# A change to a kernel

A Trainium2 kernel in raw Bass. Each change is traced through the code before it is run; then its result is given, and at the end why.

## The inputs

From the reference program:

~~~python
D_MODEL = 1024
BATCH = 1
SEQ = 256
DEPTH = 2
DEC_BATCH = 8
DEC_SEQ = 8
PAST_LEN = 256
PAGE_SIZE = 128
MIX_WIDTH = D_MODEL
N_MIXERS = 4
GROUP_WIDTH = MIX_WIDTH // N_MIXERS
HEAD_DIM = 64
ATT_HEADS = GROUP_WIDTH // HEAD_DIM
MOBA_BLOCK = 256
MOBA_TOP_K = 3
QUERY_BLOCK = 128
POOL_WINDOWS = (2, 4, 8, 16)
POOL_GROUP = GROUP_WIDTH // len(POOL_WINDOWS)
POOL_HIST = max(POOL_WINDOWS) - 1
CONV_WIDTH = 31
CONV_HIST = CONV_WIDTH - 1
GMLP_CHUNK = 128
GMLP_HEADS = 4
GMLP_HEAD_DIM = GROUP_WIDTH // GMLP_HEADS
IN_COLS = 3 * GROUP_WIDTH + GROUP_WIDTH + 2 * GROUP_WIDTH + 2 * GROUP_WIDTH
FFN_DIM = ((8 * D_MODEL // 3 + 127) // 128) * 128
RMS_EPS = 1e-6
LN_EPS = 1e-5
kernel_name = 'hymba_moba_pool_conv_gmlp_step'
~~~

The reference program's inputs, by name, type and shape:

~~~text
x_prompt: float32 [1, 256, 1024]
x_sample: float32 [8, 8, 1024]
cache_k: float32 [2, 20, 128, 4, 64]
cache_v: float32 [2, 20, 128, 4, 64]
state_pool: float32 [2, 8, 15, 256]
state_conv: float32 [2, 8, 30, 256]
page_table: int32 [8, 2]
ffn1_norm: float32 [2, 1024]
ffn1_w_gate: float32 [2, 1024, 2816]
ffn1_w_up: float32 [2, 1024, 2816]
ffn1_w_down: float32 [2, 2816, 1024]
mix_norm: float32 [2, 1024]
w_in: float32 [2, 1024, 2048]
q_norm: float32 [2, 64]
k_norm: float32 [2, 64]
pool_w: float32 [2, 4, 64, 64]
pool_scale: float32 [2, 256]
conv_w: float32 [2, 31, 256]
conv_b: float32 [2, 256]
conv_ln_g: float32 [2, 256]
conv_ln_b: float32 [2, 256]
conv_pw: float32 [2, 256, 256]
gate_norm: float32 [2, 256]
spatial_w: float32 [2, 4, 128, 128]
spatial_b: float32 [2, 4, 128]
w_out: float32 [2, 1024, 1024]
ffn2_norm: float32 [2, 1024]
ffn2_w_gate: float32 [2, 1024, 2816]
ffn2_w_up: float32 [2, 1024, 2816]
ffn2_w_down: float32 [2, 2816, 1024]
~~~

## The kernel

This version passes the check below. Parts that the changes do not touch are left out, as marked.

~~~python
from contextlib import ExitStack
import concourse.bass as bass
from concourse import mybir
F32 = mybir.dt.float32
F32R = mybir.dt.float32r
I32 = mybir.dt.int32
ALU = mybir.AluOpType
ACT = mybir.ActivationFunctionType
AX = mybir.AxisListType
P = 128
DEPTH, D_MODEL, FFN = 2, 1024, 2816
SEQ, DEC_B, DEC_T = 256, 8, 8
NS = DEC_B * DEC_T
TOK = SEQ + NS
PAST, PAGE = 256, 128
PAGES = PAST // PAGE
HEADS, HEAD = 4, 64
KEYS = PAST + DEC_T
POOL_HIST, CONV_W, CONV_HIST = 15, 31, 30
RMS_EPS, LN_EPS = 1e-6, 1e-5
SCALE = HEAD ** -0.5
DT = D_MODEL // P
FT = FFN // P
GT = 2
IT_G, IT_D, IT_I, IT_O = FT // 2, DT, 4, 2
BASE_G1 = 0
BASE_D1 = BASE_G1 + IT_G
BASE_I = BASE_D1 + IT_D
BASE_O = BASE_I + IT_I
BASE_G2 = BASE_O + IT_O
BASE_D2 = BASE_G2 + IT_G
ITS = BASE_D2 + IT_D
W8_G1, W8_I, W8_O, W8_G2, W8_ROWS = 0, IT_G, IT_G + IT_I, IT_G + IT_I + IT_O, 2 * IT_G + IT_I + IT_O
W11_ROWS = 2 * IT_D
N8, N11 = 16 * P, 11 * P
HALVES8 = ((0, 8), (0, 8), (8, 8), (8, 8))
HALVES11 = ((0, 6), (0, 6), (6, 5), (6, 5))
# ... lines 38 to 44 left out
V_QG, V_KG, V_PS, V_CB, V_LG, V_LB, V_GG, V_CW = 0, 1, 2, 4, 6, 8, 10, 12
NV = V_CW + CONV_W * GT
# ... lines 47 to 49 left out
NC_ = sum(n for _, n in CONSTS)
SMALLS = 8
STATES = 11
class Signal:
    def __init__(self, sem, per_layer, head=0):
        self.sem, self.per, self.head = sem, per_layer, head
    def at(self, layer, k):
        return layer * self.per + (k + self.head)
def hybrid_decoder(nc, xT, w8, w11, gains, vecs, consts, pool_w, conv_pw, sp_wT, sp_b,
                   cache_kT, cache_v, conv_hist, pool_hist, pages,
                   yT, kT, vT, poolT, pool_sT, convT, conv_sT, gateT):
    ctx = ExitStack()
    with ctx:
        place = [16512]
        def sb(name, shape, dt=F32, at=None):
            n = 4
            for s in shape[1:]:
                n *= s
            offset = place[0] if at is None else at[0]
            t = nc.alloc_sbuf_tensor_at(name, shape, dt, offset=offset)
            end = offset + (n + 31) // 32 * 32
            if at is None:
                place[0] = end
                assert end <= 229344, (name, end)
            else:
# ... lines 75 to 82 stand in the diff
        mix_place = place[0]
        mix_hi = sb("mix_hi", [P, DT, TOK], F32R)
        mix_lo = sb("mix_lo", [P, DT, TOK], F32R)
        norm_region = [place[0], None]
        xg_hi = sb("xg_hi", [P, DT, TOK], F32R)
        xg_lo = sb("xg_lo", [P, DT, TOK], F32R)
        norm_region[1] = place[0]
# ... lines 90 to 93 left out
        cst = sb("cst", [P, NC_])
        gain = sb("gain", [P, (3 * DEPTH + 1) * DT])
        vec = sb("vec", [P, DEPTH * NV])
        page_row = sb("page_row", [1, DEC_B * PAGES], I32)
# ... lines 98 to 102 left out
        w_sps = sb("w_sps", [NS, HEADS, DEC_B, DEC_T])
        conv_in = sb("conv_in", [P, GT, CONV_HIST + SEQ + DEC_B * (CONV_HIST + DEC_T)])
        pool_in = sb("pool_in", [P, GT, POOL_HIST + SEQ + DEC_B * (POOL_HIST + DEC_T)])
# ... lines 106 to 108 left out
        sumsq = sb("sumsq", [P, TOK])
        square = sb("square", [P, 2, TOK])
        tmp = sb("tmp", [P, 8, TOK])
# ... lines 112 to 115 left out
        k_all = sb("k_all", [P, GT, DEC_B, KEYS], at=ffn_region)
        v_past = sb("v_past", [P, DEC_B * PAGES, GT * P], at=ffn_region)
# ... lines 118 to 131 left out
        win1 = sb("win1", [P, GT, POOL_HIST + SEQ + DEC_B * (POOL_HIST + DEC_T)],
                  at=[mix_place + 2 * TOK * 4, mix_place + 5 * TOK * 4])
        win2 = sb("win2", [P, GT, POOL_HIST + SEQ + DEC_B * (POOL_HIST + DEC_T)],
                  at=[mix_place + (DT + 2) * TOK * 4, mix_place + (DT + 5) * TOK * 4])
        pool_m = tmp[:, 6:8, :]
        z_a = tmp[:, 0:2, :]
        z_g = tmp[:, 2:4, :]
        qk_square = tmp[:, 4:8, :]
        qk_root = tmp[0:8, 2, :]
        gm_sq = tmp[:, 0:2, :]
        gm_root = tmp[:, 2, :]
        gated = tmp[:, 4:6, :]
        conv_sq = tmp[:, 0:2, :]
        conv_root = tmp[:, 3, :]
        at, views = 0, {}
        for name, n in CONSTS:
            views[name] = cst[:, at:at + n]
            at += n
        ident = views["ident"]
        bank = [ctx.enter_context(nc.psum_tensor(f"bank{i}", [P, 512], F32)) for i in range(8)]
        def sig(name, per_layer, head=0):
# ... lines 153 to 161 stand in the diff
        y_out = sig("y_out", 0)
        passed = sig("passed", 0)
        split_hi = sig("split_hi", 4 * ITS)
        split = sig("split", 4 * ITS, 4)
        slots = sig("slots", 4 * ITS, 4)
        taken = sig("taken", TILES, 4)
        xg_hi_ok = sig("xg_hi_ok", 3 * DT, DT)
        xg_lo_ok = sig("xg_lo_ok", 3 * DT, DT)
        squared = sig("squared", 3 * DT, DT)
        summed = sig("summed", 3 * (DT + 1), DT + 1)
# ... lines 172 to 182 left out
        batch_taps = sig("batch_taps", 2 * CONV_W)
# ... lines 184 to 239 left out
        def split_tokens(ap2d, width, hist):
            prompt = ap2d[:, 0:hist + SEQ]
            rows = ap2d[:, hist + SEQ:hist + SEQ + DEC_B * width].rearrange("p (b t) -> p b t", b=DEC_B)
            return prompt, rows
        def batch(ap2d):
            return ap2d.rearrange("p (b t) -> p b t", b=DEC_B)
        def hold(engine, sem, value):
            engine.wait_ge(sem, value)
            engine.sem_inc(passed.sem, 1)
        block = ctx.enter_context(nc.Block())
        @block.sync
        def _(sp):
# ... lines 252 to 263 stand in the diff
                for c in range(GT):
                    _, conv_rows = split_tokens(conv_in[:, c, :], CONV_HIST + DEC_T, CONV_HIST)
                    sp.dma_start(conv_rows[:, :, 0:CONV_HIST],
                                 conv_hist[one, c, :, :, :].rearrange("a p b t -> (a p) b t")).then_inc(small_in.sem, 16)
                    _, pool_rows = split_tokens(pool_in[:, c, :], POOL_HIST + DEC_T, POOL_HIST)
                    sp.dma_start(pool_rows[:, :, 0:POOL_HIST],
                                 pool_hist[one, c, :, :, :].rearrange("a p b t -> (a p) b t")).then_inc(small_in.sem, 16)
# ... lines 271 to 287 stand in the diff
                sp.dma_start(kT[layer, :, :, :].rearrange("l c p t -> p (l c) t"), qk[:, 1:4:2, :]).then_inc(states_out.sem, 16)
                sp.dma_start(vT[layer, :, :, :].rearrange("l c p t -> p (l c) t"), z_v[:, :, :]).then_inc(states_out.sem, 16)
                sp.dma_start(poolT[layer, :, :, :].rearrange("l c p t -> p (l c) t"), pool_in[:, :, SEQ:SEQ + POOL_HIST]).then_inc(states_out.sem, 16)
                sp.dma_start(convT[layer, :, :, :].rearrange("l c p t -> p (l c) t"), conv_in[:, :, SEQ:SEQ + CONV_HIST]).then_inc(states_out.sem, 16)
                sp.dma_start(gateT[layer, :, :, :].rearrange("l c p t -> p (l c) t"), z_w[:, :, SEQ:TOK]).then_inc(states_out.sem, 16)
                for c in range(GT):
                    _, rows = split_tokens(pool_in[:, c, :], POOL_HIST + DEC_T, POOL_HIST)
                    sp.dma_start(pool_sT[layer, c, :, :, :].rearrange("l p b t -> (l p) b t"), rows[:, :, DEC_T:]).then_inc(states_out.sem, 16)
                    _, rows = split_tokens(conv_in[:, c, :], CONV_HIST + DEC_T, CONV_HIST)
# ... lines 297 to 324 stand in the diff
            sp.wait_ge(states_out.sem, states_out.at(DEPTH, 0))
        @block.gpsimd
        def _(pool):
# ... lines 328 to 337 stand in the diff
                pool.wait_ge(taken.sem, taken.at(L, T_I + 11))
                pool.wait_ge(small_in.sem, small_in.at(L, 16 * SMALLS))
                steps = [0]
                def done(ins):
                    ins.then_inc(pool_step.sem, 1)
                    steps[0] += 1
                    hold(pool, pool_step.sem, pool_step.at(L, steps[0]))
                def add(dst, src, lanes, c, shift, lead):
                    done(pool.tensor_tensor(dst[lanes, c, lead:width], src[lanes, c, lead:width],
                                            src[lanes, c, lead - shift:width - shift], ALU.add))
                low, high, every = slice(0, 64), slice(64, P), slice(0, P)
                add(win1, pool_in, every, 0, 1, 1)
                add(win1, pool_in, every, 1, 1, 1)
                add(win2, pool_in, low, 0, 1, 1)
                add(win2, win1, high, 0, 2, 3)
                add(win2, win1, every, 1, 2, 3)
                add(win1, win2, every, 1, 4, 7)
                add(win2, win1, high, 1, 8, 15)
                done(pool.tensor_copy(win2[low, 1, 15:width], win1[low, 1, 15:width]))
                hold(pool, qk_ok.sem, qk_ok.at(L, 4))
                first = views["first"].rearrange("p (c t) -> p c t", c=GT)
                for c in range(GT):
                    _, mean_rows = split_tokens(win2[:, c, :], POOL_HIST + DEC_T, POOL_HIST)
# ... lines 361 to 364 left out
                done(pool.tensor_tensor(pool_m[:, :, 0:POOL_HIST + 1], win2[:, :, POOL_HIST:2 * POOL_HIST + 1], first, ALU.mult))
                done(pool.tensor_tensor(pool_m[:, :, 0:SEQ], pool_m[:, :, 0:SEQ],
                                        pool_in[:, :, POOL_HIST:POOL_HIST + SEQ], ALU.subtract))
                for c in range(GT):
                    _, rows = split_tokens(pool_in[:, c, :], POOL_HIST + DEC_T, POOL_HIST)
# ... lines 370 to 372 left out
                assert steps[0] + 1 == pool_step.per
            with pool.Fori(0, DEPTH) as L:
                with pool.Fori(0, IT_G) as i:
                    split_iteration(L, BASE_G1, i, HALVES8)
                with pool.Fori(0, IT_D) as i:
                    split_iteration(L, BASE_D1, i, HALVES11)
                with pool.Fori(0, IT_I) as i:
                    split_iteration(L, BASE_I, i, HALVES8)
                window_sums(L)
                with pool.Fori(0, IT_O) as i:
                    split_iteration(L, BASE_O, i, HALVES8)
                with pool.Fori(0, IT_G) as i:
                    split_iteration(L, BASE_G2, i, HALVES8)
                with pool.Fori(0, IT_D) as i:
                    split_iteration(L, BASE_D2, i, HALVES11)
# ... lines 388 to 394 stand in the diff
                    if before_k:
                        before_k(n, k)
                    hi, lo = w_hi[:, j, n * P:(n + 1) * P], w_lo[:, j, n * P:(n + 1) * P]
                    pe.matmul(out, hi, in_hi[:, k, :], start=first and n == 0, stop=False)
                    pe.matmul(out, hi, in_lo[:, k, :], start=False, stop=False)
                    end = n == len(k_tiles) - 1
                    mm = pe.matmul(out, lo, in_hi[:, k, :], start=False, stop=last and end)
                mm.then_inc(slots.sem, 1)
# ... lines 403 to 408 stand in the diff
                bank_free(L, i * 4 + (tile0 + j))
                ready = (lambda n, k: pe.wait_ge(xg_lo_ok.sem, L * xg_lo_ok.per + norm * DT + k + 1)) if first and j == 0 else None
                use_slot(L, base, i, j, bank[j][:, 0:TOK], range(8), xg_hi, xg_lo, True, True, ready)
                if first and j == 0:
                    sum_squares(L, norm)
            def columns(L, base, tile0, norm, i, first=False):
                for j in range(4):
                    column(L, base, tile0, norm, i, j, first)
            def down(L, base, tile0, ffn):
                with pe.Fori(0, IT_D // 2) as i2:
                    for e in range(2):
                        i = i2 * 2 + e
                        pe.wait_ge(taken.sem, L * taken.per + i + (tile0 - 2 + 1 + 4))
                        for j, ks in enumerate((range(0, 6), range(11, 17), range(6, 11), range(17, 22))):
                            pe.wait_ge(h_lo_ok.sem, h_lo_ok.at(L, ffn * FT + ks[-1] + 1))
                            use_slot(L, base, i, j, bank[4 + e][:, 0:TOK], ks, h_hi, h_lo, j == 0, j == 3)
            def gate_up(L, base, tile0, norm):
                columns(L, base, tile0, norm, 0, first=True)
                with pe.Fori(1, IT_G) as i:
                    columns(L, base, tile0, norm, i)
# ... lines 429 to 447 left out
            def value_rows(L):
# ... lines 449 to 454 left out
                pe.matmul(bank[1][0:NS, 256:288].rearrange("p (g t) -> p g t", g=HEADS), views["e8"][0:8, :],
                          w_sp[0:8, :, 0:DEC_T], start=True, stop=True).then_inc(sp_rep.sem, 1)
# ... lines 457 to 459 left out
            def batch_scores(L):
                pe.wait_ge(pads.sem, pads.at(L, 6))
                pe.wait_ge(kv_in.sem, kv_in.at(L, kv_in.per))
# ... lines 463 to 476 left out
            def conv_mean(L):
                pe.wait_ge(taps.sem, taps.at(L, taps.per))
                pe.wait_ge(batch_taps.sem, batch_taps.at(L, batch_taps.per))
# ... lines 480 to 556 left out
            def pool_map(L):
                pe.wait_ge(s_out_ok.sem, s_out_ok.at(L, 2))
                pe.wait_ge(pool_step.sem, pool_step.at(L, pool_step.per))
# ... lines 560 to 568 left out
            with pe.Fori(0, DEPTH) as L:
# ... lines 570 to 573 left out
                pe.wait_ge(small_in.sem, small_in.at(L, small_in.per))
# ... lines 575 to 588 left out
                column(L, BASE_I, T_I, 1, 3, 3)
# ... lines 590 to 599 left out
                with pe.Fori(0, IT_O) as i:
                    for j in range(4):
                        bank_free(L, i * 4 + (T_O + j))
                        counts = dict(MIX_ORDER)
                        ready = (lambda n, k: pe.wait_ge(mix_ok.sem, mix_ok.at(L, counts[k]))) if j == 0 else None
                        use_slot(L, BASE_O, i, j, bank[j][:, 0:TOK], [k for k, _ in MIX_ORDER], mix_hi, mix_lo, True, True, ready)
                gate_up(L, BASE_G2, T_G2, 2)
                down(L, BASE_D2, T_D2, 1)
        @block.scalar
        def _(act):
            act.sem_inc(states_out.sem, 16)
# ... lines 611 to 628 stand in the diff
            def round_h(L, i, m, ffn):
                hold(act, h_ok.sem, L * h_ok.per + i * 2 + (ffn * FT + m + 1))
                act.activation(h_hi[:, bass.ds(i * 2 + m, 1), :].rearrange("p a t -> p (a t)"), tmp[:, 6 + m, :],
                               ACT.Copy).then_inc(h_hi_ok.sem, 1)
            def gate_up(L, base, tile0, ffn):
                def step(i, base_next, i_next, halves):
                    for m in range(2):
                        round_slot(L, base_next, i_next, 2 * m, halves)
# ... lines 637 to 642 stand in the diff
            def norm_tile(L, tile0, norm, d, e):
                hold(act, taken.sem, L * taken.per + d + (tile0 + 1 + taken.head))
                norm_input(L * (3 * DT) + d + norm * DT, d, e, L * summed.per + d + norm * (DT + 1))
            def down(L, base, tile0, norm, last):
                def step(i, e):
# ... lines 648 to 653 stand in the diff
                step(DT - 2, 0)
                if not last:
                    for j in range(4):
                        round_slot(L, BASE_I, 0, j, HALVES8)
                norm_tile(L, tile0, norm, DT - 1, 1)
# ... lines 659 to 669 stand in the diff
                root_of_norm(L, 0)
# ... lines 671 to 681 stand in the diff
                    act.activation(qk_square[:, t, :], qk[:, t, :], ACT.Square).then_inc(qk_sq.sem, 1)
                round_slot(L, BASE_I, 3, 0, HALVES8)
                round_slot(L, BASE_I, 3, 1, HALVES8)
                act.wait_ge(qk_sum.sem, qk_sum.at(L, 1))
                act.activation(qk_root, bank[4][0:8, 0:TOK], ACT.Sqrt, bias=eps_rms[0:8, :], scale=1.0 / HEAD).then_inc(qk_rt.sem, 1)
                round_slot(L, BASE_I, 3, 2, HALVES8)
                round_slot(L, BASE_I, 3, 3, HALVES8)
# ... lines 689 to 693 left out
                for c in range(GT):
                    act.wait_ge(gelu_ok.sem, gelu_ok.at(L, c + 1))
                    act.activation(gm_sq[:, c, :], z_w[:, c, :], ACT.Square).then_inc(gm_sq_ok.sem, 1)
                round_slot(L, BASE_O, 0, 0, HALVES8)
# ... lines 698 to 710 left out
                act.activation(gm_root[:, :], bank[6][:, 0:TOK], ACT.Sqrt, bias=eps_rms, scale=1.0 / (GT * P)).then_inc(gm_rt.sem, 1)
                for c in range(GT):
                    act.wait_ge(cv_cent.sem, cv_cent.at(L, c + 1))
                    act.activation(conv_sq[:, c, :], conv_y[:, c, :], ACT.Square).then_inc(cv_sq.sem, 1)
                round_slot(L, BASE_O, 0, 2, HALVES8)
                act.wait_ge(cv_var.sem, cv_var.at(L, 1))
                act.activation(conv_root[:, :], bank[7][:, 0:TOK], ACT.Sqrt, bias=eps_ln, scale=1.0 / (GT * P)).then_inc(cv_rt.sem, 1)
                gelu(z_u[:, 1, :], T_I + 14)
                round_slot(L, BASE_O, 0, 3, HALVES8)
                for h in range(HEADS):
                    act.wait_ge(p_tr.sem, p_tr.at(L, h + 1))
                    act.activation(prob_t[:, h, :], bank[4 + h][:, 0:3 * P], ACT.Copy).then_inc(p_copied.sem, 1)
                act.wait_ge(v_tr.sem, v_tr.at(L, 1))
                act.activation(v_tok[:, :, :].rearrange("p t n -> p (t n)"), bank[0][:, :], ACT.Copy).then_inc(v_copied.sem, 1)
                act.wait_ge(v_tr.sem, v_tr.at(L, 2))
                act.activation(v_tok_s[:, :], bank[1][0:NS, 0:GT * P], ACT.Copy).then_inc(v_copied.sem, 1)
                act.wait_ge(gm_tr.sem, gm_tr.at(L, 1))
                act.activation(w_tok[:, :, :].rearrange("p t n -> p (t n)"), bank[2][:, :], ACT.Copy).then_inc(gm_copied.sem, 1)
                act.wait_ge(gm_tr.sem, gm_tr.at(L, 2))
                act.activation(w_tok_s[:, :], bank[3][0:NS, 0:GT * P], ACT.Copy).then_inc(gm_copied.sem, 1)
                for c in range(GT):
                    act.wait_ge(p_att.sem, p_att.at(L, c + 1))
                    act.activation(mix_hi[:, c, 0:SEQ], bank[4 + c][:, 0:SEQ], ACT.Copy).then_inc(p_att_hi.sem, 1)
                for g in range(2):
                    act.wait_ge(s_tr.sem, s_tr.at(L, g + 1))
                    act.activation(prob_st[:, g, :], bank[6 + g][:, 0:PAST], ACT.Copy).then_inc(s_copied.sem, 1)
                    act.activation(prob_nt[:, g, :], bank[6 + g][0:NS, PAST:PAST + P], ACT.Copy).then_inc(s_copied.sem, 1)
                for c in range(GT):
                    hold(act, cv_ln.sem, cv_ln.at(L, c + 2))
                    act.activation(conv_y[:, c, :], conv_y[:, c, :], ACT.Silu, scale=vec[:, bass.ds(L * NV + (V_LG + c), 1)],
                                   bias=vec[:, bass.ds(L * NV + (V_LB + c), 1)]).then_inc(cv_act.sem, 1)
                for c in range(GT):
                    act.wait_ge(gm_ok.sem, gm_ok.at(L, c + 1))
                    act.activation(mix_hi[:, 6 + c, :], gated[:, c, :], ACT.Copy).then_inc(gm_hi.sem, 1)
                for g in range(2):
                    act.wait_ge(s_out.sem, s_out.at(L, g + 1))
                    act.activation(out_s[:, g, :], bank[2 + g][:, 0:GT * P], ACT.Copy).then_inc(s_out_ok.sem, 1)
                for c in range(GT):
                    hold(act, pool_mm.sem, pool_mm.at(L, c + 1))
                    act.activation(mix_hi[:, 2 + c, :], bank[(7, 3)[c]][:, 0:TOK], ACT.Identity,
                                   scale=vec[:, bass.ds(L * NV + (V_PS + c), 1)]).then_inc(pool_hi.sem, 1)
                for c in range(GT):
                    act.wait_ge(cv_pw.sem, cv_pw.at(L, c + 1))
                    act.activation(mix_hi[:, 4 + c, :], bank[4 + c][:, 0:TOK], ACT.Copy).then_inc(cv_hi.sem, 1)
                act.wait_ge(s_att.sem, s_att.at(L, 4))
                act.activation(mix_hi[:, 0:2, SEQ:TOK], att_s[:, :, :], ACT.Copy).then_inc(s_att_hi.sem, 1)
                for i in range(IT_O):
                    for j in range(4):
                        base_next, i_next = ((BASE_O, 1), (BASE_G2, 0))[i]
# ... lines 760 to 766 stand in the diff
        def _(dve):
            dve.sem_inc(taken.sem, 4)
            for n, (ap, value) in enumerate(((stat[:, 60:61], RMS_EPS), (stat[:, 61:62], LN_EPS), (q_pad[:, :, :, :], 0.0),
                                             (conv_in[:, :, 0:CONV_HIST], 0.0), (pool_in[:, :, 0:POOL_HIST], 0.0))):
                last = dve.memset(ap, value)
# ... lines 772 to 788 stand in the diff
                dve.memset(sumsq[:, :], 0.0).then_inc(summed.sem, 1)
                hold(dve, norm_ok.sem, norm_ok.at(L, n + 1))
            def gate_up(L, base, tile0, ffn):
                with dve.Fori(0, IT_G) as i:
                    for m in range(2):
                        f = L * (2 * FT) + i * 2 + (ffn * FT + m + 1)
                        tiles = L * TILES + i * 4 + (tile0 + 2 * m + taken.head)
                        done = L * slots.per + i * 4 + (4 * base + 2 * m + slots.head)
                        dve.wait_ge(slots.sem, done + 1)
                        dve.tensor_tensor(tmp[:, m, :], bank[2 * m][:, 0:TOK], rms[:, :], ALU.mult).then_inc(taken.sem, 1)
                        dve.wait_ge(slots.sem, done + 2)
                        dve.tensor_tensor(tmp[:, 4 + m, :], bank[2 * m + 1][:, 0:TOK], rms[:, :], ALU.mult).then_inc(taken.sem, 1)
                        dve.wait_ge(silu_ok.sem, f)
                        dve.wait_ge(taken.sem, tiles + 2)
                        dve.tensor_tensor(tmp[:, 6 + m, :], tmp[:, 2 + m, :], tmp[:, 4 + m, :], ALU.mult).then_inc(h_ok.sem, 1)
                        dve.wait_ge(h_hi_ok.sem, f)
                        dve.tensor_tensor(h_lo[:, bass.ds(i * 2 + m, 1), :].rearrange("p a t -> p (a t)"), tmp[:, 6 + m, :],
                                          h_hi[:, bass.ds(i * 2 + m, 1), :].bitcast(F32).rearrange("p a t -> p (a t)"),
                                          ALU.subtract).then_inc(h_lo_ok.sem, 1)
            def residual(L, base, tile0, norm, factor, tiles_an_iteration, banks):
                n_banks = len(banks)
                with dve.Fori(0, DT // n_banks) as i:
                    for e in range(n_banks):
                        d = i * n_banks + e
                        slots_a_tile = 4 // tiles_an_iteration
                        dve.wait_ge(slots.sem, L * slots.per + d * slots_a_tile + (4 * base + slots_a_tile + slots.head))
# ... lines 815 to 826 stand in the diff
            def history(c):
                return split_tokens(conv_in[:, c, :], CONV_HIST + DEC_T, CONV_HIST)[1]
            def prompt_taps(L, k0, k1):
                if k0 == 0:
                    for c in range(GT):
                        dve.wait_ge(glu_ok.sem, glu_ok.at(L, 2 * c + 1))
                        dve.tensor_scalar(conv_y[:, c, 0:SEQ], conv_in[:, c, 0:SEQ], vec[:, bass.ds(L * NV + (V_CW + c), 1)],
                                          vec[:, bass.ds(L * NV + (V_CB + c), 1)], ALU.mult, ALU.add).then_inc(taps.sem, 1)
                    k0 = 1
                assert (k1 - k0) % 5 == 0
                with dve.Fori(0, (k1 - k0) // 5) as i:
                    for u in range(5):
                        for c in range(GT):
                            dve.wait_ge(taps.sem, L * taps.per + i * 10 + (2 * (k0 + u) + c - 1))
                            dve.scalar_tensor_tensor(out=conv_y[:, c, 0:SEQ], in0=conv_in[:, c, bass.ds(i * 5 + (k0 + u), SEQ)],
                                                     scalar=vec[:, bass.ds(L * NV + i * (5 * GT) + (V_CW + (k0 + u) * GT + c), 1)],
                                                     in1=conv_y[:, c, 0:SEQ], op0=ALU.mult, op1=ALU.add).then_inc(taps.sem, 1)
            def history_taps(L, k0, k1):
                if k0 == 0:
                    dve.wait_ge(small_in.sem, small_in.at(L, small_in.per))
                    for c in range(GT):
                        dve.tensor_scalar(batch(conv_y[:, c, SEQ:TOK]), history(c)[:, :, 0:DEC_T], vec[:, bass.ds(L * NV + (V_CW + c), 1)],
                                          vec[:, bass.ds(L * NV + (V_CB + c), 1)], ALU.mult, ALU.add).then_inc(batch_taps.sem, 1)
# ... lines 850 to 863 stand in the diff
                gate_up(L, BASE_G1, T_G1, 0)
                history_taps(L, 0, CONV_HIST - DEC_T + 1)
                dve.tensor_tensor(w_sp[:, :, :], w_sp[:, :, :], views["tril"].rearrange("p (g t) -> p g t", g=1).to_broadcast([P, HEADS, P]),
                                  ALU.mult).then_inc(sp_ok.sem, 1)
                dve.tensor_copy(bias_sp[:, 0:SEQ].rearrange("p (n t) -> p n t", n=2),
                                b_sp[:, :].rearrange("p (n t) -> p n t", n=1).to_broadcast([HEADS, 2, P])).then_inc(sp_ok.sem, 1)
                dve.tensor_copy(batch(bias_sp[:, SEQ:TOK]),
                                b_sp[:, 0:DEC_T].rearrange("p (n t) -> p n t", n=1).to_broadcast([HEADS, DEC_B, DEC_T])).then_inc(sp_ok.sem, 1)
                residual(L, BASE_D1, T_D1, 1, 0.5, 1, (4, 5))
# ... lines 873 to 876 left out
                for c in range(GT):
                    dve.wait_ge(glu_sig.sem, glu_sig.at(L, c + 1))
                    dve.tensor_tensor(conv_in[:, c, CONV_HIST:CONV_HIST + SEQ], z_a[:, c, 0:SEQ], z_g[:, c, 0:SEQ], ALU.mult).then_inc(glu_ok.sem, 1)
                    dve.tensor_tensor(history(c)[:, :, CONV_HIST:], batch(z_a[:, c, SEQ:TOK]), batch(z_g[:, c, SEQ:TOK]), ALU.mult).then_inc(glu_ok.sem, 1)
                def take_pool(c):
                    dve.wait_ge(slots.sem, slots.at(L, 4 * BASE_I + 8 + 2 * c + 1))
                    dve.tensor_tensor(pool_in[:, c, POOL_HIST:POOL_HIST + SEQ], bank[2 * c][:, 0:SEQ], rms[:, 0:SEQ], ALU.mult)
                    _, rows = split_tokens(pool_in[:, c, :], POOL_HIST + DEC_T, POOL_HIST)
# ... lines 885 to 903 left out
                for c in range(GT):
                    for h2 in range(2):
                        lanes, h = slice(64 * h2, 64 * h2 + 64), 2 * c + h2
                        dve.tensor_copy(q_pad[lanes, c, :, h * DEC_T:(h + 1) * DEC_T], batch(qk[lanes, 2 * c, SEQ:TOK])).then_inc(pads.sem, 1)
                    dve.tensor_copy(k_all[:, c, :, PAST:KEYS], batch(qk[:, 2 * c + 1, SEQ:TOK])).then_inc(pads.sem, 1)
# ... lines 909 to 911 left out
                for h in range(HEADS):
                    dve.wait_ge(p_scores.sem, p_scores.at(L, h + 1))
                    dve.scalar_tensor_tensor(out=prob[:, h, :], in0=views["dist"], scalar=2.0 ** (-8.0 * (h + 1) / HEADS) / SCALE,
                                             in1=bank[4 + h][:, 0:3 * P], op0=ALU.mult, op1=ALU.add).then_inc(p_biased.sem, 1)
# ... lines 916 to 921 left out
                for g in range(2):
                    dve.wait_ge(s_scores.sem, s_scores.at(L, g + 1))
                    dve.tensor_tensor(prob_s[:, g, :], bank[4 + g][:, 0:KEYS], views["alibi"], ALU.add).then_inc(s_biased.sem, 1)
# ... lines 925 to 929 left out
                for c in range(GT):
                    dve.scalar_tensor_tensor(out=conv_y[:, c, :], in0=bank[7][:, 0:TOK], scalar=-1.0 / (GT * P), in1=conv_y[:, c, :],
                                             op0=ALU.mult, op1=ALU.add).then_inc(cv_cent.sem, 1)
# ... lines 933 to 953 left out
                dve.tensor_tensor(prob_new[:, :, :, :],
                                  prob_s[:, :, PAST:KEYS].rearrange("p g (b t) -> p g b t", b=1).to_broadcast([P, 2, DEC_B, DEC_T]),
                                  views["newm"].rearrange("p (g b t) -> p g b t", g=2, b=DEC_B), ALU.mult).then_inc(s_norm.sem, 1)
# ... lines 957 to 967 left out
                def low_part(c, out_lo, src, out_hi):
                    dve.tensor_tensor(out_lo, src, out_hi.bitcast(F32), ALU.subtract).then_inc(mix_ok.sem, 1)
# ... lines 970 to 987 left out
                for c in range(GT):
                    for h2 in range(2):
                        lanes, h = slice(64 * h2, 64 * h2 + 64), 2 * c + h2
                        src = bank[6][lanes, 2 * c * P:2 * (c + 1) * P].rearrange("p (b n) -> p b n", b=DEC_B)[:, :, h * DEC_T:(h + 1) * DEC_T]
                        dve.tensor_copy(batch(att_s[lanes, c, :]), src).then_inc(s_att.sem, 1)
# ... lines 993 to 996 left out
                hold(dve, states_out.sem, states_out.at(L, states_out.per))
                gate_up(L, BASE_G2, T_G2, 1)
                residual(L, BASE_D2, T_D2, 3, 0.5, 1, (4, 5))
def _constants(np):
    BIG = -1.0e30
# ... lines 1002 to 1010 left out
    first = np.where(q >= np.arange(P), np.arange(P) - q, BIG)
    second = np.where(q + P >= np.arange(2 * P), np.arange(2 * P) - (q + P), BIG)
    c["dist"] = np.concatenate([first, second], 1)
    row = np.arange(P)
# ... lines 1015 to 1029 left out
    first, window = np.zeros((P, GT, POOL_HIST + 1)), np.zeros((P, GT))
# ... lines 1031 to 1036 left out
def kernel(**inputs):
# ... lines 1038 to 1045 left out
    def halves(first, second):
        both = np.stack([first, second], 2)
        d, it, ab, half = both.shape[:4]
# ... lines 1049 to 1062 left out
    w8 = np.concatenate([gate_up(a["ffn1_w_gate"], a["ffn1_w_up"]), i8, o8, gate_up(a["ffn2_w_gate"], a["ffn2_w_up"])], 1)
    w11 = np.concatenate([down(a["ffn1_w_down"]), down(a["ffn2_w_down"])], 1)
# ... lines 1065 to 1069 left out
    vecs = np.concatenate([twice(a["q_norm"]), twice(a["k_norm"]), two(a["pool_scale"]), two(a["conv_b"]), two(a["conv_ln_g"]),
# ... lines 1071 to 1103 left out
    for name, shape in outs.items():
# ... lines 1105 to 1122 left out
~~~

## The check

Each version is built for the chip and then run in the instruction-level simulator with its race detector on. The run must end, and the outputs must be finite and agree with the reference within bounds. A version can fail by a data race, a semaphore race, a deadlock, NaN or inf, wrong values, a read of memory that it has not written, or a refusal by the build. The simulator fills memory that was never written with NaN and refuses most reads of bytes that still belong to an earlier tile.

## Change 1, to the kernel above

~~~diff
--- before.py
+++ after.py
@@ -75,8 +75,7 @@
                 at[0] = end
                 assert end <= at[1], (name, end, at[1])
             return t
-        raw_a = sb("raw_a", [P, N8])
-        raw_b = sb("raw_b", [P, N8])
+        raw = sb("raw", [P, 4, 8 * P])
         w_hi = sb("w_hi", [P, 4, 8 * P], F32R)
         w_lo = sb("w_lo", [P, 4, 8 * P], F32R)
         x = sb("x", [P, DT, TOK])
@@ -153,9 +152,8 @@
             return Signal(ctx.enter_context(nc.semaphore(name)), per_layer, head)
         gain_in = sig("gain_in", 0)
         consts_in = sig("consts_in", 0)
-        x_in = sig("x_in", 0)
-        raw_a_in = sig("raw_a_in", 16 * ITS)
-        raw_b_in = sig("raw_b_in", 16 * ITS)
+        x_in = [sig(f"x{n}_in", 0) for n in range(2)]
+        raw_in = [sig(f"raw{j}_in", 16 * ITS) for j in range(4)]
         small_in = sig("small_in", 16 * SMALLS)
         kv_in = sig("kv_in", 16 * 2 * DEC_B * PAGES)
         states_out = sig("states_out", 16 * STATES, 16)
@@ -252,12 +250,15 @@
             sp.dma_start(gain[:, :], gains).then_inc(gain_in.sem, 16)
             for n in range(2):
                 half = slice(n * DT // 2, (n + 1) * DT // 2)
-                sp.dma_start(x[:, half, :], xT[:, half, :]).then_inc(x_in.sem, 16)
-            def load(L, base, i, weights, row, n):
-                for buf, part, done, landed in ((raw_a, 0, 3, raw_a_in), (raw_b, 1, 4, raw_b_in)):
-                    sp.wait_ge(split.sem, L * split.per + (base + i) * 4 + done)
-                    src = weights[bass.ds(row, 1), part, :, :].rearrange("a p n -> (a p) n")
-                    sp.dma_start(buf[:, 0:n], src).then_inc(landed.sem, 16)
+                sp.dma_start(x[:, half, :], xT[:, half, :]).then_inc(x_in[n].sem, 16)
+            def load_slot(L, base, i, j, weights, row, halves):
+                sp.wait_ge(split.sem, L * split.per + (base + i) * 4 + j + 1)
+                first, count = halves[j]
+                src = weights[bass.ds(row, 1), j % 2, :, first * P:(first + count) * P].rearrange("a p n -> (a p) n")
+                sp.dma_start(raw[:, j, 0:count * P], src).then_inc(raw_in[j].sem, 16)
+            def load(L, base, i, weights, row, halves):
+                for j in range(4):
+                    load_slot(L, base, i, j, weights, row, halves)
             def load_small(L):
                 hold(sp, states_out.sem, states_out.at(L, 0))
                 one = bass.ds(L, 1)
@@ -271,17 +272,16 @@
                 for dst, src in ((w_pool, pool_w), (w_pw, conv_pw), (w_sp, sp_wT)):
                     sp.dma_start(dst[:, :, :], src[one, :, :, :].rearrange("a p c n -> (a p) c n")).then_inc(small_in.sem, 16)
                 sp.dma_start(b_sp[:, :], sp_b[one, :, :].rearrange("a g t -> (a g) t")).then_inc(small_in.sem, 16)
-            def load_past(L, b0, b1):
+            def load_past(L, b):
                 one = bass.ds(L, 1)
-                with sp.Fori(b0, b1) as b:
-                    for n in range(PAGES):
-                        page = sp.value_load(page_row[0:1, bass.ds(b * PAGES + n, 1)],
-                                             min_val=0, max_val=cache_v.shape[1] - 1)
-                        at_page = bass.ds(page, 1)
-                        sp.dma_start(k_all[:, :, bass.ds(b, 1), n * PAGE:(n + 1) * PAGE].rearrange("p c b t -> p c (b t)"),
-                                     cache_kT[one, at_page, :, :, :].rearrange("l a p c t -> (l a p) c t")).then_inc(kv_in.sem, 16)
-                        sp.dma_start(v_past[:, bass.ds(b * PAGES + n, 1), :].rearrange("p b t -> p (b t)"),
-                                     cache_v[one, at_page, :, :].rearrange("l a p n -> (l a p) n")).then_inc(kv_in.sem, 16)
+                for n in range(PAGES):
+                    page = sp.value_load(page_row[0:1, bass.ds(b * PAGES + n, 1)],
+                                         min_val=0, max_val=cache_v.shape[1] - 1)
+                    at_page = bass.ds(page, 1)
+                    sp.dma_start(k_all[:, :, bass.ds(b, 1), n * PAGE:(n + 1) * PAGE].rearrange("p c b t -> p c (b t)"),
+                                 cache_kT[one, at_page, :, :, :].rearrange("l a p c t -> (l a p) c t")).then_inc(kv_in.sem, 16)
+                    sp.dma_start(v_past[:, bass.ds(b * PAGES + n, 1), :].rearrange("p b t -> p (b t)"),
+                                 cache_v[one, at_page, :, :].rearrange("l a p n -> (l a p) n")).then_inc(kv_in.sem, 16)
             def store_states(L):
                 layer = bass.ds(L, 1)
                 sp.wait_ge(mix_ok.sem, mix_ok.at(L, mix_ok.per))
@@ -297,28 +297,27 @@
                     for half in range(2):
                         sp.dma_start(conv_sT[layer, c, :, 4 * half:4 * half + 4, :].rearrange("l p b t -> (l p) b t"),
                                      rows[:, 4 * half:4 * half + 4, DEC_T:]).then_inc(states_out.sem, 16)
-            sp.dma_start(cst[:, :], consts).then_inc(consts_in.sem, 16)
-            sp.dma_start(vec[:, :], vecs).then_inc(consts_in.sem, 16)
-            sp.dma_start(page_row[:, :], pages).then_inc(consts_in.sem, 16)
             with sp.Fori(0, DEPTH) as L:
                 with sp.Fori(0, IT_G) as i:
-                    load(L, BASE_G1, i, w8, L * W8_ROWS + W8_G1 + i, N8)
+                    load(L, BASE_G1, i, w8, L * W8_ROWS + W8_G1 + i, HALVES8)
                 load_small(L)
                 with sp.Fori(0, IT_D) as i:
-                    load(L, BASE_D1, i, w11, L * W11_ROWS + i, N11)
+                    load(L, BASE_D1, i, w11, L * W11_ROWS + i, HALVES11)
                 with sp.Fori(0, 2) as i:
-                    load(L, BASE_I, i, w8, L * W8_ROWS + W8_I + i, N8)
+                    load(L, BASE_I, i, w8, L * W8_ROWS + W8_I + i, HALVES8)
                 hold(sp, slots.sem, slots.at(L, 4 * BASE_I))
-                for n in range(2):
-                    load_past(L, n * DEC_B // 2, (n + 1) * DEC_B // 2)
-                    load(L, BASE_I, 2 + n, w8, L * W8_ROWS + (W8_I + 2 + n), N8)
+                sp.wait_ge(consts_in.sem, 48)
+                with sp.Fori(0, DEC_B // 4) as n:
+                    for j in range(4):
+                        load_slot(L, BASE_I, 2 + n, j, w8, L * W8_ROWS + (W8_I + 2) + n, HALVES8)
+                        load_past(L, n * 4 + j)
                 with sp.Fori(0, IT_O) as i:
-                    load(L, BASE_O, i, w8, L * W8_ROWS + W8_O + i, N8)
+                    load(L, BASE_O, i, w8, L * W8_ROWS + W8_O + i, HALVES8)
                 store_states(L)
                 with sp.Fori(0, IT_G) as i:
-                    load(L, BASE_G2, i, w8, L * W8_ROWS + W8_G2 + i, N8)
+                    load(L, BASE_G2, i, w8, L * W8_ROWS + W8_G2 + i, HALVES8)
                 with sp.Fori(0, IT_D) as i:
-                    load(L, BASE_D2, i, w11, L * W11_ROWS + IT_D + i, N11)
+                    load(L, BASE_D2, i, w11, L * W11_ROWS + IT_D + i, HALVES11)
             sp.wait_ge(taken.sem, taken.at(DEPTH, 0))
             sp.dma_start(yT, x[:, :, :]).then_inc(y_out.sem, 16)
             sp.wait_ge(y_out.sem, 16)
@@ -328,10 +327,9 @@
             pool.sem_inc(split.sem, 4)
             def split_iteration(L, base, i, halves):
                 for j in range(4):
-                    buf = (raw_a, raw_b)[j % 2]
-                    first, count = halves[j]
+                    count = halves[j][1]
                     pool.wait_ge(split_hi.sem, L * split_hi.per + (base + i) * 4 + j + 1)
-                    pool.tensor_tensor(w_lo[:, j, 0:count * P], buf[:, first * P:(first + count) * P],
+                    pool.tensor_tensor(w_lo[:, j, 0:count * P], raw[:, j, 0:count * P],
                                        w_hi[:, j, 0:count * P].bitcast(F32), ALU.subtract).then_inc(split.sem, 1)
             def window_sums(L):
                 width = POOL_HIST + SEQ + DEC_B * (POOL_HIST + DEC_T)
@@ -388,7 +386,6 @@
         @block.tensor
         def _(pe):
             pe.sem_inc(slots.sem, 4)
-            pe.wait_ge(consts_in.sem, 48)
             def use_slot(L, base, i, j, out, k_tiles, in_hi, in_lo, first, last, before_k=None):
                 pe.wait_ge(split.sem, L * split.per + (base + i) * 4 + (j + 1 + split.head))
                 for n, k in enumerate(k_tiles):
@@ -403,6 +400,7 @@
             def bank_free(L, tile):
                 pe.wait_ge(taken.sem, L * taken.per + tile + 1)
             def sum_squares(L, n):
+                pe.wait_ge(consts_in.sem, 48)
                 pe.wait_ge(summed.sem, L * summed.per + (n + 1) * (DT + 1))
                 pe.matmul(bank[6][:, 0:TOK], views["ones"], sumsq[:, :], start=True, stop=True).then_inc(norm_sum.sem, 1)
             def column(L, base, tile0, norm, i, j, first=False):
@@ -611,18 +609,18 @@
             def root_of_norm(L, n):
                 act.wait_ge(norm_sum.sem, norm_sum.at(L, n + 1))
                 act.activation(root[:, :], bank[6][:, 0:TOK], ACT.Sqrt, bias=eps_rms, scale=1.0 / D_MODEL).then_inc(norm_root.sem, 1)
-            def norm_input(gain_col, d, e, xg_col):
+            def round_input(gain_col, d):
                 act.activation(xg_hi[:, bass.ds(d, 1), :].rearrange("p a t -> p (a t)"), x[:, bass.ds(d, 1), :].rearrange("p a t -> p (a t)"),
                                ACT.Identity, scale=gain[:, bass.ds(gain_col, 1)]).then_inc(xg_hi_ok.sem, 1)
-                hold(act, summed.sem, xg_col)
+            def norm_input(gain_col, d, e, sum_count):
+                round_input(gain_col, d)
+                hold(act, summed.sem, sum_count)
                 act.activation(square[:, e, :], x[:, bass.ds(d, 1), :].rearrange("p a t -> p (a t)"), ACT.Square).then_inc(squared.sem, 1)
             def round_slot(L, base, i, j, halves):
-                buf, landed = ((raw_a, raw_a_in), (raw_b, raw_b_in))[j % 2]
-                first, count = halves[j]
-                if j < 2:
-                    act.wait_ge(landed.sem, L * landed.per + (base + i) * 16 + 16)
+                count = halves[j][1]
+                act.wait_ge(raw_in[j].sem, L * raw_in[j].per + (base + i) * 16 + 16)
                 act.wait_ge(slots.sem, L * slots.per + (base + i) * 4 + j + 1)
-                act.activation(w_hi[:, j, 0:count * P], buf[:, first * P:(first + count) * P], ACT.Copy).then_inc(split_hi.sem, 1)
+                act.activation(w_hi[:, j, 0:count * P], raw[:, j, 0:count * P], ACT.Copy).then_inc(split_hi.sem, 1)
             def silu(L, i, m, tile0):
                 act.wait_ge(taken.sem, L * taken.per + i * 4 + (tile0 + 2 * m + 1 + taken.head))
                 act.activation(tmp[:, 2 + m, :], tmp[:, m, :], ACT.Silu).then_inc(silu_ok.sem, 1)
@@ -637,6 +635,7 @@
                         silu(L, i, m, tile0)
                         round_slot(L, base_next, i_next, 2 * m + 1, halves)
                         round_h(L, i, m, ffn)
+                act.preload_act_table(ACT.Silu)
                 with act.Fori(0, IT_G - 1) as i:
                     step(i, base, i + 1, HALVES8)
                 step(IT_G - 1, base + IT_G, 0, HALVES11)
@@ -648,6 +647,7 @@
                     for j in range(4):
                         round_slot(L, base, i + 1, j, HALVES11)
                     norm_tile(L, tile0, norm, i, e)
+                act.preload_act_table(ACT.Sqrt)
                 with act.Fori(0, DT // 2 - 1) as i2:
                     for e in range(2):
                         step(i2 * 2 + e, e)
@@ -659,11 +659,16 @@
             eps_rms, eps_ln = stat[:, 60:61], stat[:, 61:62]
             act.wait_ge(zeros_ok.sem, 1)
             act.wait_ge(gain_in.sem, 16)
-            act.wait_ge(x_in.sem, 32)
-            with act.Fori(0, DT // 2) as i:
-                for e in range(2):
-                    d = i * 2 + e
-                    norm_input(d, d, e, d + 1)
+            act.preload_act_table(ACT.Sqrt)
+            for d in range(DT):
+                if d % (DT // 2) == 0:
+                    act.wait_ge(x_in[d // (DT // 2)].sem, 16)
+                round_input(d, d)
+            act.dma_start(cst[:, :], consts).then_inc(consts_in.sem, 16)
+            act.dma_start(vec[:, :], vecs).then_inc(consts_in.sem, 16)
+            act.dma_start(page_row[:, :], pages).then_inc(consts_in.sem, 16)
+            for d in range(DT):
+                act.activation(tmp[:, d, :], x[:, d, :], ACT.Square).then_inc(squared.sem, 1)
             with act.Fori(0, DEPTH) as L:
                 for j in range(4):
                     round_slot(L, BASE_G1, 0, j, HALVES8)
@@ -671,11 +676,15 @@
                 gate_up(L, BASE_G1, T_G1, 0)
                 down(L, BASE_D1, T_D1, 1, False)
                 root_of_norm(L, 1)
-                for c in range(GT):
-                    round_slot(L, BASE_I, 1, 2 * c, HALVES8)
-                    round_slot(L, BASE_I, 1, 2 * c + 1, HALVES8)
+                def sigmoid(c):
                     act.wait_ge(taken.sem, taken.at(L, T_I + 2 * c + 2))
                     act.activation(z_g[:, c, :], z_g[:, c, :], ACT.Sigmoid).then_inc(glu_sig.sem, 1)
+                round_slot(L, BASE_I, 1, 0, HALVES8)
+                round_slot(L, BASE_I, 1, 1, HALVES8)
+                sigmoid(0)
+                round_slot(L, BASE_I, 1, 2, HALVES8)
+                sigmoid(1)
+                round_slot(L, BASE_I, 1, 3, HALVES8)
                 for t in range(4):
                     round_slot(L, BASE_I, 2, t, HALVES8)
                     act.wait_ge(taken.sem, taken.at(L, T_I + 4 + t + 1))
@@ -760,7 +769,7 @@
                         round_slot(L, base_next, i_next, j, HALVES8)
                         norm_tile(L, T_O, 2, 4 * i + j, j % 2)
                 root_of_norm(L, 2)
-                act.wait_ge(states_out.sem, states_out.at(L, states_out.per))
+                hold(act, states_out.sem, states_out.at(L, states_out.per))
                 gate_up(L, BASE_G2, T_G2, 1)
                 down(L, BASE_D2, T_D2, 3, True)
         @block.vector
@@ -772,17 +781,19 @@
             last.then_inc(zeros_ok.sem, 1)
             dve.memset(sumsq[:, :], 0.0).then_inc(summed.sem, 1)
             dve.wait_ge(gain_in.sem, 16)
-            dve.wait_ge(x_in.sem, 32)
-            def norm_input(gain_col, d, e, tile_count, sum_count):
+            for n in range(2):
+                dve.wait_ge(x_in[n].sem, 16)
+            def input_rest(gain_col, d, tile_count):
                 one = x[:, bass.ds(d, 1), :].rearrange("p a t -> p (a t)")
                 dve.wait_ge(xg_hi_ok.sem, tile_count + 1)
                 dve.scalar_tensor_tensor(out=xg_lo[:, bass.ds(d, 1), :].rearrange("p a t -> p (a t)"), in0=one,
                                          scalar=gain[:, bass.ds(gain_col, 1)],
                                          in1=xg_hi[:, bass.ds(d, 1), :].bitcast(F32).rearrange("p a t -> p (a t)"),
                                          op0=ALU.mult, op1=ALU.subtract).then_inc(xg_lo_ok.sem, 1)
+            def add_square(squares, tile_count, sum_count):
                 dve.wait_ge(squared.sem, tile_count + 1)
                 dve.wait_ge(summed.sem, sum_count + 1)
-                dve.tensor_tensor(sumsq[:, :], sumsq[:, :], square[:, e, :], ALU.add).then_inc(summed.sem, 1)
+                dve.tensor_tensor(sumsq[:, :], sumsq[:, :], squares, ALU.add).then_inc(summed.sem, 1)
             def invert_norm(L, n):
                 dve.wait_ge(norm_root.sem, norm_root.at(L, n + 1))
                 dve.reciprocal(rms[:, :], root[:, :]).then_inc(norm_ok.sem, 1)
@@ -815,12 +826,12 @@
                         one = x[:, bass.ds(d, 1), :].rearrange("p a t -> p (a t)")
                         dve.scalar_tensor_tensor(out=one, in0=bank[banks[e]][:, 0:TOK], scalar=factor, in1=one,
                                                  op0=ALU.mult, op1=ALU.add).then_inc(taken.sem, 1)
-                        norm_input(L * (3 * DT) + d + norm * DT, d, e % 2, L * (3 * DT) + d + norm * DT,
-                                   L * summed.per + d + norm * (DT + 1))
-            with dve.Fori(0, DT // 2) as i:
-                for e in range(2):
-                    d = i * 2 + e
-                    norm_input(d, d, e, d, d)
+                        input_rest(L * (3 * DT) + d + norm * DT, d, L * (3 * DT) + d + norm * DT)
+                        add_square(square[:, e % 2, :], L * (3 * DT) + d + norm * DT, L * summed.per + d + norm * (DT + 1))
+            for d in range(DT):
+                input_rest(d, d, d)
+            for d in range(DT):
+                add_square(tmp[:, d, :], d, d)
             def take(L, t, dst, b=None):
                 dve.wait_ge(slots.sem, slots.at(L, 4 * BASE_I + t + 1))
                 dve.tensor_tensor(dst, bank[t % 4][:, 0:TOK], rms[:, :], ALU.mult).then_inc(taken.sem, 1)
@@ -850,14 +861,15 @@
                     k0 = 1
                 else:
                     hold(dve, glu_ok.sem, glu_ok.at(L, 4))
-                assert (k1 - k0) % 2 == 0
-                with dve.Fori(0, (k1 - k0) // 2) as i:
-                    for u in range(2):
+                unroll = 11 if k0 == 1 else 8
+                assert (k1 - k0) % unroll == 0
+                with dve.Fori(0, (k1 - k0) // unroll) as i:
+                    for u in range(unroll):
                         for c in range(GT):
-                            dve.wait_ge(batch_taps.sem, L * batch_taps.per + i * 4 + (2 * (k0 + u) + c - 1))
+                            dve.wait_ge(batch_taps.sem, L * batch_taps.per + i * (GT * unroll) + (2 * (k0 + u) + c - 1))
                             y = batch(conv_y[:, c, SEQ:TOK])
-                            dve.scalar_tensor_tensor(out=y, in0=history(c)[:, :, bass.ds(i * 2 + (k0 + u), DEC_T)],
-                                                     scalar=vec[:, bass.ds(L * NV + i * (2 * GT) + (V_CW + (k0 + u) * GT + c), 1)],
+                            dve.scalar_tensor_tensor(out=y, in0=history(c)[:, :, bass.ds(i * unroll + (k0 + u), DEC_T)],
+                                                     scalar=vec[:, bass.ds(L * NV + i * (GT * unroll) + (V_CW + (k0 + u) * GT + c), 1)],
                                                      in1=y, op0=ALU.mult, op1=ALU.add).then_inc(batch_taps.sem, 1)
             with dve.Fori(0, DEPTH) as L:
                 invert_norm(L, 0)
~~~

### Trace

1. The diff, in order.
- `raw_a`/`raw_b` become `raw` [P,4,1024].
- Semaphores: `x_in` becomes two, `raw_in` four.
- SP: `load_slot` per slot; `load_past` takes one batch; constant loads leave SP; loads of input iterations 2 and 3 interleave with cache loads after a new `consts_in` wait.
- Pool: reads `raw[:, j]`.
- PE: `consts_in` wait moves into `sum_squares`.
- Act: `round_input` split off; `round_slot` waits `raw_in[j]`; table preloads; constants issued from Act; initial squares go to `tmp`; sigmoid order; `states_out` wait becomes `hold`.
- DVE: `norm_input` splits into `input_rest` and `add_square`; `history_taps` unrolls by 11 or 8.

2. Space. Old: 2 × 2048 × 4 = 16384 bytes. New: 4 × 1024 × 4 = 16384 bytes. Later offsets do not move. Three semaphores are added net; the Trainium skill gives 256 per core.

3. May a `raw` slot be overwritten early? `load_slot` waits `split >= L*per + (base+i)*4 + j + 1`, and Pool starts with `sem_inc(split.sem, 4)`. Iteration 0, slot 3 needs 4: met by the initial increment. Iteration 1, slot 0 needs 5: the first split of iteration 0. Iteration 12, slot 2 needs 51 = 4 + 44 + 3: slot 2 of iteration 11. Each split follows `split_hi`, which Act raises after reading the same slot, so both readers have finished. Layer 1 adds `4*ITS`, exactly the splits of layer 0. Closed.

4. Source halves. The load takes `j % 2` as the part and `first*P:(first+count)*P`; HALVES8 gives 1024 columns for every slot. HALVES11 gives 768, 768, 640, 640, the last ending at 11*128 = 1408 = N11. Readers use `0:count*P` of the same slot, all of it just written. Closed.

5. `raw_in[j]` counts. One DMA of 16 per iteration and slot; the wait is `(base+i)*16 + 16`. The Trainium skill warns that two DMAs in flight on one semaphore can satisfy a wait early. Here the next DMA on slot j waits for that slot's split, which follows Act's wait, so only one is outstanding. The two x halves have separate semaphores; the tiles d = 0 and d = 4 wait 16 on each. Closed.

6. Does the new SP loop block? n = 0, j = 0: input iteration 2, slot 0 waits for the split of iteration 1, slot 0, then batch 0 is loaded; n = 1, j = 3 loads slot 3 and batch 7. The row is `W8_I + 2 + n`. Batches n*4+j cover 0..7, each 2 pages × 2 DMAs × 16 = 64, total 512 = `kv_in.per`. Iteration 1's rounding on Act needs PE slots of iteration 0 and the sigmoid's takes, none of which needs the cache. `batch_scores` waits for all of `kv_in`. The overwritten FFN region is guarded by the retained `hold(sp, slots.sem, slots.at(L, 4 * BASE_I))`. `value_load` of `page_row` follows `consts_in >= 48`, the sum of all three constant DMAs. Closed.

7. With PE's opening wait gone, who reads constants early? PE's first `column` runs `use_slot` on weights and `xg`, then `sum_squares`, which waits 48 before `views["ones"]`. Act's `root_of_norm` waits `norm_sum`, DVE's `invert_norm` waits `norm_root`, and both precede their reads of `vec` and views. Pool's window sums wait on `taken`, from DVE after that. Act issues these DMAs before its squares, and they wait for nothing. Closed through the norm chain.

8. Initial squares. Act writes `tmp[:, 0..7, :]`, eight slices in an eight-slice buffer, each once, so the dropped `hold` has no reuse to protect. DVE `add_square(tmp[:, d, :], d, d)` waits `squared >= d+1` and `summed >= d+1`: d = 0 meets the memset's 1, d = 7 needs 8 and leaves 9. PE waits 9. The later norm's first `square` write waits 9, still true. Could gate-up write `tmp` before the adds read? Its writes follow `invert_norm`, behind `norm_sum`, which needs all eight adds. Act's Silu writes follow `taken`. Closed.

9. `xg_hi_ok` and `xg_lo_ok` still rise by 8 initially; `input_rest(d, d, d)` waits d+1. PE's `before_k` waits for k+1 of `xg_lo_ok`. In `residual`, `input_rest` then `add_square` carry the former counts: norm 1, d = 0 gives `squared >= 9`, `summed >= 10`, the latter being 9 plus the memset. x's in-place update is seen by Act through `taken`. Closed.

10. Sigmoid order. `sigmoid(1)` now precedes `round_slot(BASE_I, 1, 3)`. It waits `T_I + 4`, the takes of iteration 0, whose four slots were rounded in `down`. Does it need iteration 1, slot 3? No: PE's iteration 0 columns do not read it. The DVE take lines are left out, but the count names only iteration 0's four tiles. No cycle shows.

11. Taps. First call: k0 becomes 1, k1 = 23, 22 taps, 2 trips of 11. i = 0, u = 0, c = 0 waits 1; i = 1 waits 22 + 1 = 23 = taps 0..10 of both groups (22) plus tap 11's c = 0? For k = 12, c = 0, the count finished must include k = 11, c = 0, which is item 23: right. The last, k = 22, c = 1, waits 22 + 22 + 1 - 1 = 44, item k = 21, c = 1. The scalar offset `i * GT * unroll` follows the k-major layout. The remaining call is in left-out lines; taps 23..30 are eight, one trip of 8, if made in one call.

12. Table preloads. They write no tensor. Does a preload swallow a needed wait? The states wait ahead of the second `gate_up` became a `hold`, so it is consumed before the preload; `gain_in` and `zeros_ok` stand before the first preload in Act's in-order stream. The Trainium skill says ScalarE's queue is strict FIFO. Where an implied table switch is still needed, the same skill says a load is inserted before the activation.

13. Weighing. No count or lifetime disagrees. The riskiest new access is the initial squares in `tmp`, closed by `dve.wait_ge(squared.sem, tile_count + 1)` and, for reuse, by the norm chain; next is slot reuse of `raw`, closed by the `split` wait. The residue is the preload call and the unseen tap call. The forecast is a pass.

Verdict before the run: it passes the check (chance of passing: 84 in 100).

### Result

The version passed the check.

## Why change 1 passed

A near version failed with a semaphore race:

~~~text
SemaphoreRace: Activation (I-3035) waits for semaphore $102 x_in >= 16, which can be met by SP (I-103) (incremented it to 16) and also by SP (I-104) (incremented it to 32): on hardware the wait may pass after either.
~~~

From that version to this one:

~~~diff
--- before.py
+++ after.py
@@ -153,5 +153,5 @@
         gain_in = sig("gain_in", 0)
         consts_in = sig("consts_in", 0)
-        x_in = sig("x_in", 0)
+        x_in = [sig(f"x{n}_in", 0) for n in range(2)]
         raw_in = [sig(f"raw{j}_in", 16 * ITS) for j in range(4)]
         small_in = sig("small_in", 16 * SMALLS)
@@ -251,5 +251,5 @@
             for n in range(2):
                 half = slice(n * DT // 2, (n + 1) * DT // 2)
-                sp.dma_start(x[:, half, :], xT[:, half, :]).then_inc(x_in.sem, 16)
+                sp.dma_start(x[:, half, :], xT[:, half, :]).then_inc(x_in[n].sem, 16)
             def load_slot(L, base, i, j, weights, row, halves):
                 sp.wait_ge(split.sem, L * split.per + (base + i) * 4 + j + 1)
@@ -663,5 +663,5 @@
             for d in range(DT):
                 if d % (DT // 2) == 0:
-                    act.wait_ge(x_in.sem, 16 * (1 + d // (DT // 2)))
+                    act.wait_ge(x_in[d // (DT // 2)].sem, 16)
                 round_input(d, d)
             act.dma_start(cst[:, :], consts).then_inc(consts_in.sem, 16)
@@ -770,5 +770,5 @@
                         norm_tile(L, T_O, 2, 4 * i + j, j % 2)
                 root_of_norm(L, 2)
-                act.wait_ge(states_out.sem, states_out.at(L, states_out.per))
+                hold(act, states_out.sem, states_out.at(L, states_out.per))
                 gate_up(L, BASE_G2, T_G2, 1)
                 down(L, BASE_D2, T_D2, 3, True)
@@ -782,5 +782,6 @@
             dve.memset(sumsq[:, :], 0.0).then_inc(summed.sem, 1)
             dve.wait_ge(gain_in.sem, 16)
-            dve.wait_ge(x_in.sem, 32)
+            for n in range(2):
+                dve.wait_ge(x_in[n].sem, 16)
             def input_rest(gain_col, d, tile_count):
                 one = x[:, bass.ds(d, 1), :].rearrange("p a t -> p (a t)")
~~~

The easiest place to break is the start, where x arrives as two DMAs, as it did before the change, and Act no longer waits for both before rounding. Previously `act.wait_ge(x_in.sem, 32)` covered the whole, so which half landed first did not matter. Act now reads tiles 0 to 3 after the first half alone.

The near version kept one semaphore and waited `16 * (1 + d // (DT // 2))`, that is 16 at d = 0. The message says that this wait "can be met by SP (I-103)" and "also by SP (I-104)": the count does not say which half arrived. The passing version gives each DMA its own semaphore, `.then_inc(x_in[n].sem, 16)`, and Act waits `act.wait_ge(x_in[d // (DT // 2)].sem, 16)` at d = 0 and d = 4. DVE waits 16 on each.

The rule is the message's. The Trainium skill's DMA page gives the same hazard: engines finish independently, so two DMAs in flight on one semaphore can fill a wait early.

The `raw` slots have the same shape, guarded by four `raw_in` semaphores and the `split` wait, which leave one load outstanding per semaphore. The near diff also turns the `states_out` wait into `hold`; the message does not mention it, so its need is not shown. Nothing here was run on a chip.

The trace in hindsight. Step 5 decided it: "The two x halves have separate semaphores", with 16 waited at d = 0 and d = 4. That is the line the near version lacked, although step 13 names the squares in `tmp` as riskiest.

Step 7 is false in "they wait for nothing": the three constant DMAs stand behind Act's waits on `zeros_ok`, `gain_in` and both `x_in` semaphores. Its conclusion holds, since none of those depends on the constants.

Step 11's second tap call rested on left-out lines. Step 12's reading of `hold` and the preloads was a guess. The pass settles, for the simulator, that the build accepts the preloads and that the unseen call satisfies the unroll assertion.

To carry over. When a wait for all of several DMAs is split into earlier waits for parts, check that each part has its own semaphore, or that each later part's DMA is ordered after the earlier wait or after the DMAs that wait counts, because otherwise a partial count on a shared one does not say which DMA landed.
